# A change to a kernel

A Trainium2 kernel in Tile. Each change is traced through the code before it is run; then its result is given, and at the end why.

## The inputs

From the reference program:

~~~python
D_MODEL = 1024
BATCH = 1
SEQ = 1024
DEPTH = 1
CHUNK = 64
N_META = 16
ATTN_HEADS = 8
ATTN_HEAD_DIM = 64
ATTN_WIDTH = ATTN_HEADS * ATTN_HEAD_DIM
Q_BLOCK = 128
SSM_WIDTH = 512
SSM_GROUP = 16
SSM_GROUPS = SSM_WIDTH // SSM_GROUP
SSM_STATE = 64
D_FF = 2816
CONV_WIDTH = 3
RMS_EPS = 1e-6
SPLITS = (ATTN_WIDTH, 2 * ATTN_WIDTH, 3 * ATTN_WIDTH, 3 * ATTN_WIDTH + ATTN_HEADS,
          3 * ATTN_WIDTH + ATTN_HEADS + SSM_WIDTH)
IN_WIDTH = 3 * ATTN_WIDTH + ATTN_HEADS + SSM_WIDTH + 2 * D_MODEL
kernel_name = "hybrid_fox_s5_convffn_meta"
_drawn_inputs = setup_inputs
def setup_inputs(seed: int = 0) -> dict:
    key = jax.random.key(seed)
    ks = jax.random.split(key, 24)
    f32 = jnp.float32
    n = lambda k, shape, s: jax.random.normal(k, shape, f32) * s
    L = DEPTH
    log_dt = jax.random.uniform(ks[13], (L, SSM_GROUPS), f32, math.log(1e-3), math.log(1e-1))
    lam_im = jnp.broadcast_to(math.pi * jnp.arange(SSM_STATE, dtype=f32), (L, SSM_GROUPS, SSM_STATE))
    return {
        "x": jax.random.normal(ks[0], (BATCH, SEQ, D_MODEL), f32),
        "meta_tokens": n(ks[1], (N_META, D_MODEL), 1.0),
        "norm_mix_g": 1.0 + n(ks[2], (L, D_MODEL), 0.02),
        "w_in": n(ks[3], (L, D_MODEL, IN_WIDTH), D_MODEL ** -0.5),
        "b_forget": 2.0 + n(ks[4], (L, ATTN_HEADS), 0.5),
        "w_attn_out": n(ks[5], (L, ATTN_WIDTH, D_MODEL), ATTN_WIDTH ** -0.5),
        "ssm_lambda_re": -0.5 + n(ks[6], (L, SSM_GROUPS, SSM_STATE), 0.01),
        "ssm_lambda_im": lam_im + n(ks[7], (L, SSM_GROUPS, SSM_STATE), 0.01),
        "ssm_b_re": n(ks[8], (L, SSM_GROUPS, SSM_STATE, SSM_GROUP), (2 * SSM_GROUP) ** -0.5),
        "ssm_b_im": n(ks[9], (L, SSM_GROUPS, SSM_STATE, SSM_GROUP), (2 * SSM_GROUP) ** -0.5),
        "ssm_c_re": n(ks[10], (L, SSM_GROUPS, SSM_GROUP, SSM_STATE), SSM_STATE ** -0.5),
        "ssm_c_im": n(ks[11], (L, SSM_GROUPS, SSM_GROUP, SSM_STATE), SSM_STATE ** -0.5),
        "ssm_d": n(ks[12], (L, SSM_WIDTH), 1.0),
        "ssm_log_dt": log_dt,
        "w_glu": n(ks[14], (L, SSM_WIDTH, 2 * D_MODEL), SSM_WIDTH ** -0.5),
        "w_o": n(ks[15], (L, D_MODEL, D_MODEL), D_MODEL ** -0.5),
        "norm_ffn_g": 1.0 + n(ks[16], (L, D_MODEL), 0.02),
        "w_ffn_up": n(ks[17], (L, D_MODEL, 2 * D_FF), D_MODEL ** -0.5),
        "ffn_conv_w": n(ks[18], (L, CONV_WIDTH, 2 * D_FF), CONV_WIDTH ** -0.5),
        "ffn_conv_b": n(ks[19], (L, 2 * D_FF), 0.01),
        "w_ffn_down": n(ks[20], (L, D_FF, D_MODEL), D_FF ** -0.5),
        "norm_final_g": 1.0 + n(ks[21], (D_MODEL,), 0.02),
    }
def setup_inputs(seed=0):
    import zlib
    import numpy as np
    out = dict(_drawn_inputs(seed))
    spreads = {}
    factors = {'norm_mix_g': 6.29,
     'ssm_lambda_re': 8.0,
     'ssm_lambda_im': 2.953,
     'ssm_b_re': 4.144,
     'ssm_b_im': 4.179,
     'ssm_c_re': 4.199,
     'ssm_c_im': 4.172,
     'ssm_log_dt': 3.037,
     'norm_ffn_g': 4.012,
     'ffn_conv_b': 8.0,
     'norm_final_g': 2.747}
    for name, (base, spread) in spreads.items():
        noise = np.random.default_rng([zlib.crc32(name.encode()), seed]).standard_normal(out[name].shape)
        drawn = base * np.exp(spread * noise) if base else spread * noise
        out[name] = __import__('jax').numpy.asarray(drawn.astype(out[name].dtype))
    for name, factor in factors.items():
        out[name] = (out[name] * factor).astype(out[name].dtype)
    return out
~~~

## The kernel

This version passes the check below. Parts that the changes do not touch are left out, as marked.

~~~python
import math
from contextlib import ExitStack
import concourse.bass as bass
import concourse.tile as tile
from concourse import mybir
from concourse.masks import make_identity
from concourse._compat import with_exitstack
F = mybir.dt.float32
R = mybir.dt.float32r
I32 = mybir.dt.int32
BF = mybir.dt.bfloat16
AF = mybir.ActivationFunctionType
# ... lines 13 to 16 left out
P = 128
D = 1024
KD = D // P
META = 16
SEQ = 1024
L = META + SEQ
H = 8
DH = 64
AW = H * DH
SW = 512
G = 32
GC = 16
# ... lines 29 to 33 left out
LQ = L - T0
CH = 8
NCH = L // CH
GQ = G // 4
# ... lines 38 to 41 left out
TILES = [(0, META)] + [(META + P * i, P) for i in range(SEQ // P)]
# ... lines 43 to 45 left out
    def tile(self, shape, dtype, tag, **k):
        return self.tags.get(tag, self.rest).tile(shape, dtype, tag=tag, **k)
@with_exitstack
def block_kernel(ctx, tc, x, meta, xbt, x0t, g1t, w_q, w_k, w_v, w_f, w_u, w_g, b_f, w_ao, lam_d, bw_d, cw_d,
# ... lines 50 to 53 left out
    V, S, GP, PE, SY = nc.vector, nc.scalar, nc.gpsimd, nc.tensor, nc.sync
    def pool(stack, name, bufs=1, side=None, **k):
# ... lines 56 to 67 left out
        return pp.tile([P, 512], F, tag="mm", name="mm", bufs=3)
    def po_ps():
        return pp.tile([P, 512], F, tag="po", name="po", bufs=1)
# ... lines 71 to 76 left out
    def t_ps(name="tp"):
        return pp.tile([P, 512], F, tag="tp", name=name, bufs=2)
    ident = cp.tile([P, P], F, name="ident")
    make_identity(nc, ident)
    nhalf = cp.tile([P, 1], F, name="nhalf")
    one = cp.tile([P, 1], F, name="one")
# ... lines 83 to 88 left out
    o_d = dp.tile([AW, L], F, name="o_d")
# ... lines 90 to 107 left out
    def split_lo(eng, out_, src, hi):
        return eng.tensor_tensor(out_, src, hi.bitcast(F), ALU.subtract)
    late, n_act = [], [0]
    def lo_by_dma(lo, hi, src):
        S.activation(lo, hi.bitcast(F), AF.Copy, scale=-1.0)
        GP.dma_start(lo, src.bitcast(R), accum_op=ALU.add)
# ... lines 114 to 142 left out
        for _ in gen:
            pass
    def norm_factor(pl, src, n, bufs=10, sq=None, behind=None):
# ... lines 146 to 158 left out
        V.scalar_tensor_tensor(out=xs[:n], in0=src, scalar=rs[:n], in1=gB[:n], op0=ALU.mult, op1=ALU.mult)
    def to_feature(xs, n, dhi, dlo, col, bank=st_ps):
        los = []
        for hf in range(2):
            tp = bank()
# ... lines 164 to 171 left out
        return pp.tile([P, 512], F, tag="mm", name="mm", bufs=3)
    def seven(pl, A, B, kh, pieces, shift, top, bot):
# ... lines 174 to 176 left out
        st = []
# ... lines 178 to 207 left out
        for q in st:
# ... lines 209 to 218 left out
    def token_forms(k, whole, f, T):
# ... lines 220 to 228 left out
        for f_, t_ in zip((f3, f2, f1, f4), (T[2], T[1], T[0], T[3])):
            S.copy(t_[0], f_)
            split_lo(V, t_[1], f_, t_[0])
    turn = [0]
    def rot():
        turn[0] += 1
        return (t_ps, s_ps, t_ps, s_ps, po_ps)[turn[0] % 5]()
    xp = pool(ctx, "feat", side="left")
    xhi = xp.tile([P, KD, L], R, name="xhi")
    xlo = xp.tile([P, KD, L], R, name="xlo")
# ... lines 239 to 245 left out
    uraw = [wp.tile([P, 2, SW], F, tag="raw", name="uraw") for _ in range(2)]
    uraw += [sp.tile([P, 2, SW], F, tag="Tm", name="uraw", bufs=2) for _ in range(2)]
    uh = [wp.tile([P, 2, SW], R, tag=tag, name="uh") for tag in ("whi", "wlo") for _ in range(2)]
    xm = sp.tile([META, D], F, tag="tq", name="xm", bufs=3)
    xT = {0: [sp.tile([P, 4, UN], F, tag="tq", name="xa", bufs=3) for _ in range(2)]}
    g1T = n1.tile([P, KD], F, name="g1T")
    ld = S.dma_start(g1T, g1t)
    after(S.activation(nhalf, one, AF.Copy, scale=-0.5), ld)
    ssm_log, ssm_outs, ssm_loads, ssm_steps = ssm(tc, after, sp, sio, st_ps, ident, u_d, y_d, lam_d, bw_d, cw_d, d_sk, l_dt)
    queue = []
    def load(dst, src):
        queue.append(SY.dma_start(dst, src))
# ... lines 258 to 264 left out
    def load_block(b, tag):
        xT[b] = [sp.tile([P, 4, UBLK[b][1]], F, tag=tag, name="xT", bufs=2) for _ in range(2)]
# ... lines 267 to 270 left out
        tag, bufs = ("Gm", 2) if i in (5, 6) else ("sy", 3)
# ... lines 272 to 277 left out
    us2, ul2 = (sp.tile([P, 2, n, SW if n == 2 else NCH], dt, tag=tag, name=nm, bufs=1)
                for n, dt, tag, nm in ((CH, F, "pd", "usb"), (2, R, "pc", "ul")))
    ul = [sio.tile([P, 2, SW], R, tag="U", name="ul", bufs=2) for _ in range(2)] + [ul2[:, i] for i in range(2)]
    st_u = ExitStack()
    up = pool(st_u, "uproj", side="left")
    us = [up.tile([P, CH, NCH], F, tag="usb", name="usb", bufs=2) for _ in range(2)]
    us += [us2[:, i] for i in range(2)]
    def part(ps, m, k, t, n):
# ... lines 286 to 291 left out
    head = []
# ... lines 293 to 299 left out
    def factors(b):
        tp = t_ps()
        t0, n_ = UBLK[b]
        for i in TB[b]:
            t, n = TILES[i]
            rs = norm_factor(n1, place[i][:n], n, behind=head[0])
            rb = rbs[:n, i % 3]
            V.tensor_copy(rb, rs[:n].broadcast_to([n, P]))
            PE.transpose(tp[:, t - t0:t - t0 + n], rb, ident[:n, :n])
        S.copy(spread[b], tp[:, :n_])
# ... lines 310 to 321 left out
    def u_product(b, m):
        ps = mm_ps()
        for k in range(KD):
            part(ps, m, k, *UBLK[b])
# ... lines 326 to 329 left out
    first = [mm_ps() for _ in range(4)]
    for k0, n in FIRST:
        j, sl = k0 // 2, slice(k0 % 2, k0 % 2 + n)
        for k in range(k0, k0 + n):
            features(0, k)
        cp_ = S.copy(uh[j][:, sl], uraw[j][:, sl])
        split_lo(V, ul[j][:, sl], uraw[j][:, sl], uh[j][:, sl])
        for m in range(4):
            for k in range(k0, k0 + n):
                part(first[m], m, k, 0, UN)
    head.append(cp_)
# ... lines 341 to 354 left out
    for b in (2, 3):
        last = normed_features(b)[1]
        if b == 2:
            gate0 = [(sio if tag == "sy" else sp).tile([P, KD, P], dt, tag=tag, name="g0", bufs=n)
                     for dt, tag, n in ((F, "Tm", 2), (R, "sy", 3), (R, "Tm", 2))]
# ... lines 360 to 362 left out
        else:
            late.append(last)
        if b == 3:
            for q in (0, 1):
                factors(q)
            for q in (0, 1):
                cp_, last = normed_features(q)
            late.append(cp_)
# ... lines 371 to 373 left out
    for m in range(4):
        ub = us[m][:, :, :rs01.shape[1] // CH]
        after(V.tensor_tensor(ub, ub, by_chunks(rs01), ALU.mult), last)
# ... lines 377 to 382 left out
    next(ssm_steps)
    after(ssm_log[n_log], ready)
    ssm_in, ssm_out, ssm_chain = next(ssm_steps)
    chains = {}
    def begin(q):
        ssm_in(q)
        chains[q] = ssm_chain(q)
        next(chains[q])
# ... lines 391 to 397 left out
    wf = fp.tile([P, KD, 64], R, name="wf")
# ... lines 399 to 403 left out
    split_lo(GP, wf[:, :, 32:32 + H], fraw, wf[:, :, :H])
# ... lines 405 to 407 left out
    okeep = {}
    def gate_chunk(i, pl, tanh):
# ... lines 410 to 425 left out
        if tanh:
            GP.tensor_scalar(gs, gs, 0.5, 0.5, ALU.mult, ALU.add)
            if pl is not gp_ and i == KD - 1:
                okeep["g"] = gs
# ... lines 430 to 437 left out
    def advance(q):
        while n_gate[0] < BEHIND[q]:
            next(gates)
# ... lines 441 to 443 left out
    def forget():
# ... lines 445 to 447 left out
        for t, n in BLK:
# ... lines 449 to 452 left out
            for r, a in ((0, 0), (32, HL)):
                lo, up_ = max(t, a), min(t + n, a + HL)
                if lo < up_:
                    sl, ri = slice(lo - a, up_ - a), slice(r, r + H)
# ... lines 457 to 460 left out
    def forget_steps(fl_, fx, ct, behind):
        after(V.scalar_tensor_tensor(out=fx, in0=fl_, scalar=-1.0, in1=fl_, op0=ALU.mult, op1=ALU.max), behind)
        for k_ in (dict(func=AF.Exp, scale=-1.0), dict(func=AF.Ln, bias=one[:FR])):
# ... lines 464 to 467 left out
        V.scalar_tensor_tensor(out=fx, in0=fl_, scalar=0.0, in1=fx, op0=ALU.min, op1=ALU.subtract)
        V.tensor_tensor_scan(fl_, one[:FR].broadcast_to([FR, HL]), fx, 0.0, ALU.mult, ALU.add)
# ... lines 470 to 477 left out
    after(ssm_log[n_log], last)
    begin(1)
    for q in range(4):
        next(chains[q])
# ... lines 482 to 487 left out
        if q == 1:
            next(ssm_steps)
# ... lines 490 to 496 left out
    def qk_tiles(pr):
        return {n: qps[pr % 2].tile([P, L], R, tag=n, name=n) for n in ("q0", "q1", "k0", "k1", "kl")}
    def project_qk(pr, t_, between=None):
        order = [None]
        for w in range(2):
            whi, wlo = wchunk((w_q, w_k)[w][pr], KD, GP, act=pr == 0)
            for t, n in BLK:
                ps = mm_ps()
                yield from dense_steps(ps[:, :n], whi, wlo, xhi[:, :, t:t + n], xlo[:, :, t:t + n], KD)
                s_ = slice(t, t + n)
                p0, p1 = ps[:64, :n], ps[64:, :n]
                if w == 0:
                    S.copy(t_["q0"][:64, s_], p0)
                    S.copy(t_["q1"][64:, s_], p1)
                    split_lo(V, t_["q0"][64:, s_], p0, t_["q0"][:64, s_])
                    split_lo(V, t_["q1"][:64, s_], p1, t_["q1"][64:, s_])
                else:
                    c0 = S.copy(t_["k0"][:64, s_], p0)
                    if order[0] is not None:
                        after(c0, order[0])
                    after(S.copy(t_["k1"][64:, s_], p1), c0)
                    after(S.copy(t_["k0"][64:, s_], p0), c0)
                    c0 = S.copy(t_["k1"][:64, s_], p1)
                    if between is not None and t + n < L:
                        next(between)
                        order[0] = between.send(c0)
                    split_lo(V, t_["kl"][:64, s_], p0, t_["k0"][:64, s_])
                    split_lo(V, t_["kl"][64:, s_], p1, t_["k1"][64:, s_])
        if between is not None:
            next(between)
# ... lines 527 to 531 left out
    zs = [[pl.tile([P, 2, L], R, name=f"z{w}{r}") for w in "hl"] for r, pl in enumerate((zqa, zqc))]
    T3, T2, T1 = ([zqb.tile([P, 2, TH], R, name=f"z{i}{w}") for w in "hl"] for i in (3, 2, 1))
# ... lines 534 to 538 left out
    def load_z():
        zts = []
        for m in range(4):
# ... lines 542 to 546 left out
            zts.append(zt)
        def split_z(m):
# ... lines 549 to 551 left out
            cut = split_lo(V, zl, zts[m][:, :, :w_], zh)
# ... lines 553 to 556 left out
        def part(r, h_, k):
            return zts[2 * r + k][:, :, NC2 * h_:NC2 * h_ + NC2]
        T4 = zblock(0, 1)
        for k in range(2):
            fa, fb = (gz["cg"].tile([P, L], F, tag="cg", name="zf", bufs=2) for _ in range(2))
            f1, f2, f3, f4 = (fold(f_[:, TH * q:TH * q + TH]) for f_ in (fa, fb) for q in range(2))
            after(V.tensor_tensor(f1, part(0, 1, k), part(0, 0, k), ALU.subtract), ssm_log[-1])
            after(GP.tensor_tensor(f3, part(1, 1, k), part(0, 1, k), ALU.subtract), ssm_outs[7])
            V.tensor_tensor(f2, part(1, 1, k), f1, ALU.subtract)
            V.tensor_tensor(f4, part(1, 0, k), f2, ALU.subtract)
            for f_, t_ in zip((fa, fa, fb, fb), (T1, T2, T3, T4)):
                q = 0 if t_ is T1 or t_ is T3 else TH
                hi, lo = t_[0][:, k], t_[1][:, k]
                after(S.copy(hi, f_[:, q:q + TH]), ssm_outs[6])
                split_lo(V, lo, f_[:, q:q + TH], hi)
            last_z = split_z(2 + k)
        return T4, last_z
    def glu(i):
# ... lines 575 to 579 left out
        def split_q(src):
# ... lines 581 to 583 left out
            split_lo(GP if n_used[0] % 7 in (5, 6) else V, t_[:, 1], src, t_[:, 0])
# ... lines 585 to 595 left out
    def gate(i, gs, ms, cg, behind=None):
        for q in range(3):
            sl = slice(342 * q, 342 * q + 342)
            sg = S.activation(cg[:, sl], cg[:, sl], AF.Sigmoid)
            if behind is not None:
                after(sg, behind)
            GP.tensor_tensor(cg[:, sl], cg[:, sl], gs[:, sl], ALU.mult)
            last = V.tensor_tensor(ms[:, sl], ms[:, sl], cg[:, sl], ALU.mult)
        SY.dma_start(m_d[P * i:P * i + P], ms)
        return last
# ... lines 606 to 610 left out
    for q in range(4):
        t_ = wp.tile([P, 2, 2, 2, P], R, tag="wlo" if q % 2 else "whi", name="ops")
        slots += [t_[:, 0], t_[:, 1]]
    t_ = zp.tile([P, 2, 2, 2, P], R, name="ops")
# ... lines 615 to 622 left out
    vt = vp.tile([P, len(TILES), H, P], R, name="vt")
    GP.memset(vt[:, 0].bitcast(F), 0.0)
    st_wv = ExitStack()
    wvp = pool(st_wv, "wv", side="left")
    wvh = wvp.tile([P, KD, AW], R, name="wvh")
    wvl = wvp.tile([P, KD, AW], R, name="wvl")
    def value_weights(q):
# ... lines 630 to 636 left out
        sl = slice(2 * q, 2 * q + 2)
        cp_ = S.copy(wvh[:, sl], raw)
        split_lo(V, wvl[:, sl], raw, wvh[:, sl])
        return cp_
    def values():
# ... lines 642 to 646 left out
        ahead = {c: lead(mm_ps(), *TILES[c]) for c in (1, 2)}
        for c, (t, n) in [*enumerate(TILES)][1:] + [(0, TILES[0])]:
            ps = ahead.get(c) or mm_ps()
            o = ps[:n]
            if c == 0:
                stacked(ps, vstk, wvh, wvl)
                mv = wvp.tile([32 + META, AW], F, name="mv")
# ... lines 654 to 656 left out
                p3 = mv.rearrange("p (h d) -> p h d", d=DH)
                for r in (0, 32):
                    S.copy(vt[r:r + n, c, :, :DH], p3[r:r + n])
                    split_lo(V, vt[r:r + n, c, :, DH:], p3[r:r + n], vt[r:r + n, c, :, :DH])
                continue
            else:
                if c not in ahead:
# ... lines 664 to 666 left out
            p3 = o.rearrange("p (h d) -> p h d", d=DH)
            S.copy(vt[:n, c, :, :DH], p3)
            split_lo(V, vt[:n, c, :, DH:], p3, vt[:n, c, :, :DH])
    firsts = [value_weights(q) for q in range(4)]
    gate(*last_glu, behind=firsts[3])
    vstk = stack(wvp, 0, META)
# ... lines 673 to 678 left out
    qps.append(pool(st_k, "qkB", side="left"))
    ap = pool(st_a, "attn", side="left")
    tm = ap.tile([P, META + 256], R, name="tm")
    GP.memset(tm.bitcast(F), 0.0)
    KS = [META + P * c for c in range(len(TILES))]
    qzero = [[ap.tile([P, P], R, name=f"qz{e}{j}") for j in range(2)] for e in range(2)]
# ... lines 685 to 687 left out
    pinned, shared = [None], []
    def pin(inst):
        if pinned[0] is not None:
            after(inst, pinned[0])
        pinned[0] = inst
        return inst
    def scores(t_, e, c, fb):
        t, n = TILES[c]
        kc = KS[c]
        Qs, Ks = t_[f"q{e}"], t_[f"k{e}"]
        hr = slice(64 * e, 64 * e + 64)
        m_ = max(n, 32)
        dg = kc - n
        qz = qzero[e][c % 2]
        GP.tensor_copy(qz[hr, :m_], Qs[hr, t:t + m_].bitcast(F))
        fm = ap.tile([P, P], F, tag="fm", name="fm", bufs=2)
        GP.affine_select(out=fm[:n, :n], in_=fb[:n, dg:kc], pattern=[[-1, n]],
                         compare_op=ALU.is_ge, fill=-1e30, base=0, channel_multiplier=1)
        pt = shared.pop() if c == 1 else ap.tile([P, L], F, tag="pt", name="pt", bufs=4)
        if c == 0:
            shared.append(pt)
            pt = pt[:, L - META:]
        mx = ap.tile([P, 6], F, tag="mx", name="mx", bufs=4)
        low = 3e38
        nb = -(-kc // 512)
        w = -(-kc // nb // 8) * 8
        ns = 0
        for b in range(nb):
            a0, a1 = b * w, min(kc, b * w + w)
            ps = s_ps()
            pin(PE.matmul(ps[:m_, :a1 - a0], Qs[:, t:t + m_], Ks[:, a0:a1], start=True, stop=False))
            pin(PE.matmul(ps[:m_, :a1 - a0], qz[:, :m_], t_["kl"][:, a0:a1], start=False, stop=True))
            for lo, hi, src in ((a0, min(a1, dg), fb), (max(a0, dg), a1, None)):
                if hi <= lo:
                    continue
                s_ = fb[:n, lo:hi] if src is not None else fm[:n, lo - dg:hi - dg]
                V.tensor_tensor_reduce(out=pt[:n, lo:hi], in0=ps[:n, lo - a0:hi - a0], in1=s_, scale=-0.125,
                                       scalar=low, op0=ALU.add, op1=ALU.min, accum_out=mx[:n, ns:ns + 1])
                low = mx[:n, ns:ns + 1]
                ns += 1
        nm = mx[:, 4:]
        S.activation(pt[:n, :kc], pt[:n, :kc], AF.Exp, bias=low, scale=-1.0, accum_out=nm[:n, 0:1])
# ... lines 730 to 793 stand in the diff
    GAN = len(QBLK) * 3 * KD
    stream = iter(())
    quota = [0.0, 0.0]
    marks = []
    def take(n):
        for _ in range(n):
            mm = next(stream, None)
            if mm is not None:
                pin(mm)
    def fill(part):
        quota[0] += quota[1] * part
        n = int(quota[0])
        quota[0] -= n
        take(n)
    def chain_(*gens):
        for g_ in gens:
            yield from g_
    def o_block(k, h_):
        return w_o[512 * k:512 * k + 512, 512 * h_:512 * h_ + 512]
    def out_weight_sums(i, first):
        steps = [[(3, o_block(0, 0), False), (1, o_block(0, 1), False)],
                 [(3, o_block(0, 1), True), (1, o_block(1, 1), True)],
                 [(2, to_d[3], False)], [(2, o_block(1, 1), True)], [(5, to_d[2], False)], [(5, o_block(1, 0), True)]]
        for p, src, more in steps[i] if i < len(steps) else ():
            d_ = GP.dma_start(to_d[p], src, accum_op=ALU.add) if more else SY.dma_start(to_d[p], src)
            after(d_, first)
    NP = H // 2
    shapes = [((0, 1, 2) if c == 1 else (c, c + 1), e) for c in range(1, len(TILES), 2) for e in range(2)]
    units = [(pr, cs, e) for pr in range(NP) for cs, e in shapes]
    mm_n[1] = False
    tiles_of, fbs, pts_of, obs = {0: qk}, {}, {}, {}
    last_pair = NP - 1
    def fill_of(pr):
        gens, cnt = [], 0
        if pr < last_pair:
            tiles_of[pr + 1] = qk_tiles(pr + 1)
            gens.append(project_qk(pr + 1, tiles_of[pr + 1]))
            cnt += QKN
        for i in range(sum(GA[:pr]), sum(GA[:pr + 1])):
            gens.append(gate_chunk(i, ap, True))
            cnt += GAN
        return chain_(*gens), cnt
    def spare_tiles():
        spare = qk_tiles(last_pair + 1)
        okeep[last_pair] = (spare["q0"], spare["q1"])
        okeep[0] = (spare["k0"], spare["k1"])
        of = spare["kl"].bitcast(F)
        SY.dma_start(of, o_d[:P])
        S.copy(spare["k0"], of)
        split_lo(GP, spare["k1"], of, spare["k0"])
    def scores_of(u, which):
        if u >= len(units):
            return
        pr, cs, e = units[u]
        if which == 0 and cs[0] == 0:
            if e == 0 and pr == last_pair:
                spare_tiles()
            fb = ap.tile([P, L], F, tag="fb", name="fb", bufs=2)
            SY.dma_start(fb, f_d[2 * pr + e].partition_broadcast(P))
            fbs[pr, e] = fb
        pts_of.setdefault(u, [])
        for c in (cs[:-1] if which == 0 else cs[-1:]):
            pts_of[u].append(scores(tiles_of[pr], e, c, fbs[pr, e]))
    stream, cnt = fill_of(0)
    take(24)
    cnt -= 24
    for u, n in ((0, 14), (1, 14)):
        scores_of(u, 0)
        take(n // 2)
        if u == 0:
# ... lines 864 to 892 stand in the diff
        SY.dma_start(dbg["o_d"], o_d)
    mm_n[1] = True
    st_o = ExitStack()
    mp = pool(st_o, "merged", side="right")
    merged = [mp.tile([P, LQ], F, tag=f"mr{i}", name=f"mr{i}") for i in range(KD)]
    st_m = ExitStack()
    mg = pool(st_m, "mergein", side="left")
    for m in (1, 2):
        of = merged[KD - m]
        S.dma_start(of, o_d[P * m:P * m + P, T0:])
        okeep[m] = mg.tile([P, LQ], R, name=f"ohi{m}"), mg.tile([P, LQ], R, name=f"olo{m}")
        S.copy(okeep[m][0], of)
        split_lo(V, okeep[m][1], of, okeep[m][0])
    added = []
    def side_loads(i):
        ga = None
        if i < KD - 1:
            ga = mg.tile([P, LQ], F, tag="ga", name="ga", bufs=2)
            SY.dma_start(ga, g_d[P * i:P * i + P])
        ld = SY.dma_start(merged[i], m_d[P * i:P * i + P])
        if i > 2:
            after(ld, added[i - 3])
        return ga
    def flat(t_):
        return t_.rearrange("p k n -> p (k n)")
    MINUS = (1, 2, 3, 6)
    JOINS = {4: 0, 5: 1, 6: 3}
    own_w = {0: (0, 0), 4: (1, 0), 6: (1, 1)}
    featq = [[flat(t_)[:, 2048 * q + 512 * w:2048 * q + 512 * w + 512] for w in range(4)]
             for t_ in (xhi, xlo) for q in range(4)]
    slots_of = {0: featq[:4], 4: featq[4:], 5: featq[:4], 2: featq[4:], 3: featq[:4]}
    wr = {}
    def out_weights(p, q, pl, tag, bufs=2):
        t_ = pl.tile([P, 2, 512], F, tag=tag, name="wr", bufs=bufs)
        src = (o_block(*own_w[p]) if p in own_w else to_d[p])[256 * q:256 * q + 256]
        ld = SY.dma_start(t_, src.rearrange("(c p) d -> p c d", p=P))
        if p == 4:
            after(ld, added[2 + 2 * q])
        for i in range(2):
            wr[p, 2 * q + i] = t_[:, i], src[P * i:P * i + P]
    def out_forms(p, j):
        a11, a21, a12, a22 = (merged[4 * k + j][:, 2 + 512 * h_:514 + 512 * h_] for k in range(2) for h_ in range(2))
        sub, add = ALU.subtract, ALU.add
# ... lines 936 to 946 left out
        split_lo(GP if p in (0, 4, 5) else V, slot[1], a_, slot[0])
        b_, src = wr.pop((p, j))
        S.copy(slot[2], b_)
        if p in (0, 4):
            split_lo(V, slot[3], b_, slot[2])
# ... lines 952 to 954 left out
    for mm in gate_chunk(KD - 1, mg, True):
        tc.add_manual_dep(mm.ins, marks[-1].ins.name, mybir.DependencyInfo(
            mybir.DependencyClass.NoSync, mybir.DependencyReason.DATA), reason="reserve")
    os_ = [(m, *(o[:, -LQ:] for o in okeep[m])) for m in (0, 3, 1, 2)]
    for i in range(KD):
        ga = ga0 if i == 0 else side_loads(i)
        ga = ga if i < KD - 1 else okeep["g"]
# ... lines 962 to 965 left out
        for t, n in QBLK:
            ps = mm_ps()
            for m, oh, ol in os_:
                PE.matmul(ps[:, :n], whi[:, m, :], oh[:, t:t + n], start=(m == 0), stop=False)
                PE.matmul(ps[:, :n], whi[:, m, :], ol[:, t:t + n], start=False, stop=False)
                PE.matmul(ps[:, :n], wlo[:, m, :], oh[:, t:t + n], start=False, stop=(m == 2))
            V.tensor_tensor(ga[:, t:t + n], ps[:, :n], ga[:, t:t + n], ALU.mult)
        added.append(V.tensor_tensor(mi, mi, ga, ALU.add))
# ... lines 974 to 979 left out
    u2t = [n2.tile([P, 2, 512], F, tag="xs", name="u2", bufs=2) for _ in range(2)]
    u2 = [t_[:, i] for t_ in u2t for i in range(2)]
    hm = n2.tile([2, D], F, name="hm")
    mstk = n2.tile([P, 12, 64], R, name="mstk")
# ... lines 984 to 990 left out
    small = [sm_.tile([P, 4, 512], R, name=f"op{q}") for q in range(4)]
# ... lines 992 to 997 left out
    split_lo(GP, mstk[:, :, 32:34], md, mstk[:, :, :2])
    HALF = [slice(0, 512), slice(512, D)]
    def meta_product(ps, q, p, start=True, stop=True):
        for i, (_, _, bh, bl) in enumerate(slots_of[p]):
            PE.matmul(ps[:64], mstk[:, 4 * q + i], bh, start=start and i == 0, stop=False, skip_group_check=True)
            PE.matmul(ps[:64], mstk[:, 4 * q + i], bl, start=False, stop=stop and i == 3, skip_group_check=True)
# ... lines 1004 to 1007 left out
    SETS = ((m_ps, m_ps, m_ps, po_ps), (s_ps, t_ps, s_ps, t_ps))
    held = {}
    def out_product(p, t):
# ... lines 1011 to 1015 left out
        to = {0: u2[t], 1: bot[:, r_], 2: u2[t], 3: bot[:, r_], 4: top[:, l_], 5: bot[:, l_], 6: top[:, r_]}[p]
        ts_ = slice(P * t, P * t + P)
        for i, (ah, al, bh, bl) in enumerate(slots_of[p]):
            k_ = dict(skip_group_check=True)
# ... lines 1020 to 1029 left out
    def normed(c, dst, n):
# ... lines 1031 to 1037 left out
        to_feature(xs, n, xhi, xlo, TILES[c][0] if c else T0)
# ... lines 1039 to 1045 left out
    def ring():
        t_ = rp.tile([P, 2, KH, P], R, tag="sw", name="sw", bufs=8)
        return t_[:, 0], t_[:, 1]
    def split_q(src):
        hi, lo = ring()
        S.copy(hi, src)
        split_lo(V, lo, src, hi)
# ... lines 1053 to 1055 left out
    def glue(g_, v_, c):
        S.activation(g_, g_, AF.Silu)
        (V if c == NFF - 1 else GP).tensor_tensor(v_, v_, g_, ALU.mult)
# ... lines 1059 to 1069 left out
        GP.tensor_tensor(g_[:, l_], v_[:, r_], e_[:, l_], ALU.add)
        GP.tensor_tensor(e_[:, r_], v_[:, r_], e_[:, r_], ALU.subtract)
        GP.tensor_tensor(g_[:, r_], g_[:, l_], v_[:, l_], ALU.subtract)
        for p, t_ in ((1, e_[:, l_]), (2, g_[:, l_]), (3, e_[:, r_]), (6, g_[:, r_])):
# ... lines 1074 to 1079 left out
    def plain_steps(c, parts=(QBLK,), ws={}):
# ... lines 1081 to 1085 left out
        for part, (m, tag) in ((part, mt) for part in parts for mt in halves):
            if m not in ws:
                ws[m] = pair_weights(m)
            if part is parts[0]:
                res[tag] = conv_out(m, tag)
            w2, o = ws[m], res[tag]
            for t, n in part:
                w = min(n, SEQ - t)
                ps = mm_ps()
                sl = slice(T0 + t, T0 + t + w + 2)
# ... lines 1096 to 1100 left out
                o_ = o[:, t:t + w]
                S.activation(o_, ps[:, :w], AF.Identity, bias=cwc(3, m), scale=cwc(0, m))
                for j in (1, 2):
                    V.scalar_tensor_tensor(out=o_, in0=ps[:, j:w + j], scalar=cwc(j, m), in1=o_,
# ... lines 1105 to 1124 left out
    for p in (0, 4, 1, 5, 2, 3, 6):
# ... lines 1126 to 1137 left out
        if p == 0:
            xy = t_ps()
# ... lines 1140 to 1142 left out
        elif p == 4:
            xy = t_ps()
# ... lines 1145 to 1162 left out
    for t in range(4):
        next(first_pair)
# ... lines 1165 to 1173 left out
    T = [[tq.tile([P, KH, NH], R, name=f"t{i}{w}") for w in "hl"] for i in range(4)]
    sums = []
    def combine(a, b, op):
        f_ = rp.tile([P, KH, P], F, tag="sf", name="sf", bufs=2)
        sums.append(GP.tensor_tensor(f_, a, b, op))
# ... lines 1179 to 1207 left out
    def block_pair(c):
# ... lines 1209 to 1216 left out
        for h_, m, tag in ((hg, NFF + c, "og"), (hv, c, "ov")):
# ... lines 1218 to 1222 left out
            res.append(o)
# ... lines 1224 to 1233 left out
    small = [down1.tile([P, 4, 512], R, name=f"op{q}") for q in range(4)]
# ... lines 1235 to 1238 left out
    groups = [(8, 9), (7, 0, 1), (2, 3, 4), (5, 6, 10)]
    turn_of = {j: n for n, j in enumerate(j for grp in groups for j in grp)}
# ... lines 1241 to 1245 left out
    def behind(ld, j):
        if h_load and j in groups[1]:
            after(ld, h_load[-1])
    LAST = NFF // 2 - 1
    FROM = {0: (0, 0), 4: (1, 0), 5: (1, 1)}
    def load_form(p, j):
        t_ = dpool[turn_of[j] % 4 // 2].tile([P, 512], F, tag={0: "a00", 4: "a01", 1: "a10", 2: "a11", 5: "a00", 3: "a01", 6: "a10"}[p],
                                    name="ar", bufs=2)
# ... lines 1254 to 1259 left out
        behind(SY.dma_start(t_, src), j)
        return t_
    def load_pair(j):
        for k in range(2):
            c0 = P * (2 * j + k)
            for h_ in range(2):
                behind(SY.dma_start(raw_tile(j, k, h_), a_d[c0:c0 + P, 512 * h_:512 * h_ + 512]), j)
    def forms(p, j):
        b_ = down1.tile([P, 512], F, tag="w", name="wr", bufs=8)
        behind(SY.dma_start(b_, w_block(*own_w[p], j) if p in own_w else t_d[p][P * j:P * j + P]), j)
# ... lines 1270 to 1284 left out
        slot = ops.pop(0)
        eng = GP if p in (0, 4, 5) else V
        for q, src in ((0, a_), (2, b_)):
            hi = S.copy(slot[q], src)
            if first_copy and j in groups[0] and p >= 5:
                after(hi, first_copy[1])
            cut = split_lo(eng, slot[q + 1], src, slot[q])
            if first_add and eng is V and j in groups[0] and p > 2:
                after(cut, first_add[1 if p == 3 else 3])
            if eng is V and j in groups[-1] and p == 6:
# ... lines 1295 to 1298 left out
    def banks(g, p):
        if p in JOINS:
            return held[JOINS[p]]
        held[p] = [b() for b in SETS[(g + (p == 1 or p == 2 and g == len(groups) - 1)) % 2]]
# ... lines 1303 to 1315 left out
    LEFT, RIGHT = slice(0, 512), slice(512, D)
# ... lines 1317 to 1320 left out
    def store(c, cols, eng=SY, src=None):
        eng.dma_start(out[P * c:P * c + P, cols], hs[c][:, cols] if src is None else src)
# ... lines 1323 to 1331 left out
    def row_done(c, cols, evicted, more=False):
        s_, sq_ = square(c, cols)
        inst = evicted
        if squared and squared[0][0] != c:
            c1, s1 = squared.pop()
# ... lines 1337 to 1342 left out
            powered.append((c1, rs))
        if len(powered) > 1 and not more:
            right_half(*powered.pop(0), inst)
        squared.append((c, s_))
    def rows_end(c):
# ... lines 1348 to 1354 left out
        after(sc_, right_half(*powered.pop(0), va_))
        left_half(c, rs, S)
        store(c, RIGHT)
        right_half(*powered.pop(0), sc_)
    def product(g, p, slots, first, last):
# ... lines 1360 to 1362 left out
        parts = [(t, whole) for t in range(4)]
        if last and p in (3, 6):
            parts[3:] = [(3, (0, 288)), (3, (288, 224))]
# ... lines 1366 to 1368 left out
        for t, (c0, n) in parts:
            bk = held["end"] if last and p in (3, 6) and c0 else bks[t]
# ... lines 1371 to 1373 left out
            ts_ = slice(P * t, P * t + P)
            ps = bk[:, c0:c0 + n]
            for i, (ah, al, bh, bl) in enumerate(slots):
                k_ = dict(skip_group_check=True)
# ... lines 1378 to 1381 left out
            if first and p == 0:
                first_copy.append(S.copy(to, ps))
            elif first and p in (1, 5):
                S.activation(to, ps, AF.Copy, scale=-1.0 if p in MINUS else 1.0)
            else:
                first_add.append(V.tensor_tensor(to, to, ps, ALU.subtract if p in MINUS else ALU.add))
            if g == 2 and p == 3:
                GP.dma_start(bot, h_d[P * (4 + t):P * (4 + t) + P], accum_op=ALU.add)
            if last and p == 6:
                row_done(t, slice(512 + c0, 512 + c0 + n), first_add[-1], t == 3)
                if t == 3 and c0:
                    rows_end(t)
                continue
            if last and n == 288:
                continue
            if not last:
                continue
# ... lines 1399 to 1401 left out
            if p in (5, 3):
                after(add_square(*sums_.pop(0)), first_add[-1])
            if p == 4:
                sums_.append((t, square(t, l_)[0]))
            elif p == 5:
                sums_.append((4 + t, square(4 + t, l_)[0]))
# ... lines 1408 to 1411 left out
    ORDER = (0, 4, 1, 2, 5, 3, 6)
    items = [(g, p) for g in range(len(groups)) for p in ORDER]
    turns = items[:-len(ORDER)] + [(len(groups) - 1, p) for p in (0, 2, 4, 1, 5, 3, 6)]
    items[-len(ORDER):] = [(len(groups) - 1, p) for p in (0, 1, 2, 4, 5, 3, 6)]
# ... lines 1416 to 1450 left out
def ssm(tc, after, sp, sio, s_ps, ident, u_d, y_d, lam_d, bw_d, cw_d, d_sk, l_dt):
    nc = tc.nc
    V, S, GP, PE, SY = nc.vector, nc.scalar, nc.gpsimd, nc.tensor, nc.sync
# ... lines 1454 to 1460 left out
        log.append(V.scalar_tensor_tensor(out=o, in0=a, scalar=c, in1=b, op0=op0, op1=op1))
    bufs = dict(Gm=2, Tm=2, Wi=2, U=2, tq=3, sy=3, wr=2, wi=2, dt8=1, ta=1, tb=1, pc=1, pd=1, dg=1)
# ... lines 1463 to 1477 left out
    def rest():
# ... lines 1479 to 1503 left out
        def both(t_, shape):
# ... lines 1505 to 1519 left out
        a, th = ath[:, 0], ath[:, 1]
# ... lines 1521 to 1529 left out
        cs, t1 = sm(W2), sm(W)
# ... lines 1531 to 1551 left out
        pr, pi = pw[:, 0], pw[:, 1]
# ... lines 1553 to 1568 left out
        for _ in range(3):
# ... lines 1570 to 1637 left out
        def output_tables(qt, pl=None):
            g0, bcx, bcp = views(qt)
            Gm = pl.tile([P, GQ, CH + 1, GC], F, tag="Gm", name="Gm", bufs=1) if pl else big("Gm", [P, GQ, CH + 1, GC])
            tm = big("tq", [P, GQ, CH + 1, GC], "tm")
# ... lines 1642 to 1675 left out
        def chain(qt):
# ... lines 1677 to 1716 left out
            _, Gm, Tm = state.pop(qt)
# ... lines 1718 to 1758 left out
def kernel(**inputs):
# ... lines 1760 to 1766 left out
    for name, a in _laid_out(**inputs).items():
        a = _np.ascontiguousarray(a)
        arrays[f"in_{name}_dram"] = a
        args.append(nc.dram_tensor(f"in_{name}_dram", a.shape, _mybir.dt.from_np(a.dtype), kind="ExternalInput").ap())
    for i, (shape, dtype) in enumerate(_OUTS):
        dt = _mybir.dt.from_np(_np.dtype(dtype))
        args.append(nc.dram_tensor(f"out_{i}_dram", shape, dt, kind="ExternalOutput").ap())
# ... lines 1774 to 1777 left out
~~~

## The check

Each version is built for the chip and then run in the instruction-level simulator with its race detector on. The run must end, and the outputs must be finite and agree with the reference within bounds. A version can fail by a data race, a semaphore race, a deadlock, NaN or inf, wrong values, a read of memory that it has not written, or a refusal by the build. The simulator fills memory that was never written with NaN and refuses most reads of bytes that still belong to an earlier tile. Tile gives a tile its slot at its first write; tiles of one tag take their slots in the order in which the code first writes them, while other ready work may be reordered; a deadlock over slots is found when the kernel is built.

## Change 1, to the kernel above

~~~diff
--- before.py
+++ after.py
@@ -730,64 +730,79 @@
         V.reciprocal(nm[:n, 1:2], nm[:n, 0:1])
         GP.tensor_scalar(pt[:n, :kc], pt[:n, :kc], nm[:n, 1:2], 1.0, ALU.mult, ALU.mult)
         return pt
-    def pv(h, cs, pts, ob, ahead, behind):
-        e = h % 2
+    def steps_of(u):
+        pr, cs, e = units[u]
+        h, pts = 2 * pr + e, pts_of[u]
         off = 0 if cs[0] else META
         cs, main = (cs[1:], pts[1:]) if off else (cs, pts)
         w = off + 256
-        po = po_ps()
         groups = [(j, j + 1) for j in range(1, cs[-1], 2)]
+        bank = []
         def order(grp):
             return grp[::-1] if grp[-1] > cs[0] else grp
-        def meta_keys():
+        def meta_turns():
             tp = t_ps()
-            o = 0
-            for p_ in pts:
-                n = P if p_ in main else META
-                pin(PE.transpose(tp[:META, o:o + n], p_[:n, :META], ident[:n, :n]))
-                o += n
-            S.copy(tm[:META, :w], tp[:META, :w])
-            split_lo(V, tm[32:32 + META, :w], tp[:META, :w], tm[:META, :w])
-        def turn(grp):
-            tp = t_ps()
-            z = 0
-            for gi, kk in enumerate(order(grp)):
-                for ci, p_ in enumerate(main):
-                    k0 = TILES[kk][0]
-                    o = (2 * gi + ci) * P
-                    if kk > cs[ci]:
-                        z = o + P
-                        continue
-                    pin(PE.transpose(tp[:, o:o + P], p_[:, k0:k0 + P], ident))
-            th = ap.tile([P, 512], R, tag="th", name="th", bufs=2)
-            tl = ap.tile([P, 512], R, tag="tl", name="tl", bufs=2)
-            S.copy(th[:, z:], tp[:, z:])
-            split_lo(V, tl[:, z:], tp[:, z:], th[:, z:])
-            return th, tl
-        part = 1 / (1 + len(groups))
-        meta_keys()
-        nxt = turn(groups[0])
-        ahead()
-        fill(part)
-        marks.append(pin(PE.matmul(po[:, :w], vt[:, 0, h, :], tm[:, :w], start=True, stop=False,
-                                   skip_group_check=True)))
-        for g_, grp in enumerate(groups):
-            th, tl = nxt
-            if g_ + 1 < len(groups):
-                nxt = turn(groups[g_ + 1])
+            def one(p_, o, n):
+                return lambda: PE.transpose(tp[:META, o:o + n], p_[:n, :META], ident[:n, :n])
+            def split():
+                S.copy(tm[:META, :w], tp[:META, :w])
+                split_lo(V, tm[32:32 + META, :w], tp[:META, :w], tm[:META, :w])
+            head = [one(pts[0], 0, META)] if off else []
+            return head + [one(p_, off + P * ci, P) for ci, p_ in enumerate(main)], split
+        def meta_products():
+            bank.append(po_ps())
+            return [lambda: PE.matmul(bank[0][:, :w], vt[:, 0, h, :], tm[:, :w], start=True, stop=False,
+                                      skip_group_check=True)]
+        def of(grp):
+            parts = []
+            def turns():
+                tp = t_ps()
+                todo, z = [], 0
+                for gi, kk in enumerate(order(grp)):
+                    for ci, p_ in enumerate(main):
+                        o, k0 = (2 * gi + ci) * P, TILES[kk][0]
+                        if kk > cs[ci]:
+                            z = o + P
+                        else:
+                            todo.append(lambda o=o, p_=p_, k0=k0: PE.transpose(tp[:, o:o + P], p_[:, k0:k0 + P],
+                                                                               ident))
+                def split():
+                    th = ap.tile([P, 512], R, tag="th", name="th", bufs=2)
+                    tl = ap.tile([P, 512], R, tag="tl", name="tl", bufs=2)
+                    S.copy(th[:, z:], tp[:, z:])
+                    split_lo(V, tl[:, z:], tp[:, z:], th[:, z:])
+                    parts.extend((th, tl))
+                return todo, split
+            def products():
+                th, tl = parts
+                low, high = [], []
+                for gi, kk in enumerate(order(grp)):
+                    q0 = P if kk > cs[0] else 0
+                    a, b = off + q0, slice(gi * 256 + q0, gi * 256 + 256)
+                    last = grp == groups[-1] and gi == 1
+                    low.append(lambda kk=kk, a=a, b=b: PE.matmul(
+                        bank[0][:DH, a:w], vt[:, kk, h, :DH], tl[:, b], start=False, stop=False,
+                        skip_group_check=True))
+                    high.append(lambda kk=kk, a=a, b=b, last=last: PE.matmul(
+                        bank[0][:, a:w], vt[:, kk, h, :], th[:, b], start=False, stop=last, skip_group_check=True))
+                return low + high
+            return turns, products
+        def evict():
+            ob = obs[cs[-1]]
+            o_ = ob[64 * e:64 * e + 64, :w]
+            S.copy(o_, bank[0][64:, :w])
+            V.tensor_tensor(o_, bank[0][:64, :w], o_, ALU.add)
+            if e == 0:
+                return
+            t = TILES[cs[0]][0] - off
+            if pr == last_pair:
+                oh, ol = okeep[pr]
+                S.copy(oh[:, t:t + w], ob[:, :w])
+                split_lo(V, ol[:, t:t + w], ob[:, :w], oh[:, t:t + w])
             else:
-                behind()
-            fill(part)
-            for gi, kk in enumerate(order(grp)):
-                last = kk == order(groups[-1])[-1]
-                q0 = P if kk > cs[0] else 0
-                for t_ in (th, tl):
-                    mk = pin(PE.matmul(po[:, off + q0:w], vt[:, kk, h, :], t_[:, gi * 256 + q0:gi * 256 + 256],
-                                       start=False, stop=last and t_ is tl, skip_group_check=True))
-            marks.append(mk)
-        o_ = ob[64 * e:64 * e + 64, :w]
-        S.copy(o_, po[64:, :w])
-        V.tensor_tensor(o_, po[:64, :w], o_, ALU.add)
+                SY.dma_start(o_d[P * pr:P * pr + P, t:t + w], ob[:, :w])
+        return [(u, t_, p_, evict if k == len(groups) else None)
+                for k, (t_, p_) in enumerate([(meta_turns, meta_products)] + [of(g_) for g_ in groups])]
     GA = [2, 1, 1, 3]
     UW = {2: 1.2, 4: 1.0, 6: 0.95, 8: 0.9}
     QKN = 2 * len(BLK) * 3 * KD
@@ -864,29 +879,60 @@
             scores_of(u, 1)
         take(n - n // 2)
         cnt -= n
-    for u, (pr, cs, e) in enumerate(units):
-        if cs[0] == 0 and e == 0:
-            if pr:
-                stream, cnt = fill_of(pr)
-            weight = sum(2 * UW[x] for x in UW)
-            quota[0] = 0.0
-        quota[1] = cnt * UW[cs[-1]] / weight
-        if 0 < pr < 3 and e == 0:
-            out_weight_sums(4 * (pr - 1) + (cs[-1] - 2) // 2, marks[-1])
-        if e == 0:
-            obs[cs] = ap.tile([P, META + 256], F, tag="ob", name="ob", bufs=1)
-        pv(2 * pr + e, cs, pts_of.pop(u), obs[cs], lambda: scores_of(u + 1, 1), lambda: scores_of(u + 2, 0))
-        if e == 1:
-            t, w = TILES[cs[0]][0], sum(TILES[c][1] for c in cs)
-            if pr == last_pair:
-                oh, ol = okeep[pr]
-                S.copy(oh[:, t:t + w], obs[cs][:, :w])
-                split_lo(V, ol[:, t:t + w], obs[cs][:, :w], oh[:, t:t + w])
-            else:
-                SY.dma_start(o_d[P * pr:P * pr + P, t:t + w], obs[cs][:, :w])
-        if (cs, e) == shapes[-1]:
-            for mm in stream:
-                pin(mm)
+    n_steps = [1 + cs[-1] // 2 for _, cs, _ in units]
+    ends = [sum(n_steps[:u + 1]) - 1 for u in range(len(units))]
+    steps = {}
+    def turns(k):
+        if k > ends[-1]:
+            return [], None
+        if k not in steps:
+            u = next(u for u, last in enumerate(ends) if k <= last)
+            for n, st in enumerate(steps_of(u)):
+                steps[ends[u] - n_steps[u] + 1 + n] = st
+        return steps[k][1]()
+    def ahead(k):
+        for which in range(2):
+            if k + 2 - which in ends:
+                scores_of(ends.index(k + 2 - which) + 2, which)
+    for k in range(2):
+        todo, split = turns(k)
+        for t_ in todo:
+            pin(t_())
+        split()
+    ahead(-1)
+    for k in range(ends[-1] + 1):
+        u, _, products, evict = steps[k]
+        pr, cs, e = units[u]
+        if u == 0 or k == ends[u - 1] + 1:
+            if cs[0] == 0 and e == 0:
+                if pr:
+                    for mm in stream:
+                        pin(mm)
+                    stream, cnt = fill_of(pr)
+                weight = sum(2 * UW[x] for x in UW)
+                quota[0] = 0.0
+            quota[1] = cnt * UW[cs[-1]] / weight
+            if 0 < pr < 3 and e == 0:
+                out_weight_sums(4 * (pr - 1) + (cs[-1] - 2) // 2, marks[-1])
+            if e == 0:
+                obs[cs[-1]] = ap.tile([P, META + 256], F, tag="ob", name="ob", bufs=1)
+        todo, split = turns(k + 2)
+        mul = products()
+        if len(mul) > 1:
+            both = [mk for n in range(4) for mk in (todo[n:n + 1] + mul[n:n + 1])]
+        else:
+            both = todo + mul
+        for mk in both:
+            mk = pin(mk())
+        marks.append(mk)
+        if split:
+            split()
+        if evict:
+            evict()
+        ahead(k)
+        fill(1 / n_steps[u])
+    for mm in stream:
+        pin(mm)
     st_a.close()
     st_v.close()
     if "o_d" in dbg:
~~~

### Trace

1. Diff, in order.
- Hunk 1 replaces `pv` by `steps_of(u)`. It touches PSUM tags "tp" (2) and "po" (1), the tile `tm`, tags "th" and "tl" (2 each), and `ob`. The `tl` product is narrowed to `bank[0][:DH, a:w]` with `vt[:, kk, h, :DH]`. Eviction and the `o_d`/`okeep` stores move inside.
- Hunk 2 replaces the unit loop by a flat step loop. Transposes of step k+2 are interleaved with the products of step k. `ahead(k)` now issues the score work, `obs` is keyed by `cs[-1]`, and the stream is drained at the start of a pair.
- The loop header `for u, n in ((0, 14), (1, 14)):` and `if u == 0:` stand outside both hunks and are unchanged.

2. Step numbering. `TILES` has 9 entries, so `shapes` gives (0,1,2), (3,4), (5,6), (7,8), each for e=0 and e=1. `n_steps = 1 + cs[-1] // 2` gives 2,2,3,3,4,4,5,5 per pair. `groups` for cs[-1]=2 is [(1,2)], for 4 it is [(1,2),(3,4)], and for 8 it has four entries. With the meta step the counts agree. `ends` starts 1, 3, 6, 9, 13, 17, 22, 27.

3. Does `tm`, a single tile, get overwritten before it is read? Unit 0's meta product is k=0 and unit 1's meta step is 2. At k=0, `turns(2)` makes transposes, `both = todo + mul` issues them and then the product reading `tm`, and only after that does `split()` write `tm`. For longer units the rewrite comes later still. Tile tracks this WAR, so the order holds.

4. Are two "th" slots enough? The prologue fills one for step 1. Step 2 is a meta step with none. At k=4 (meta of unit 2, product only), `turns(6)` fills step 6 while step 5 is held. At k=5 `turns(7)` is a meta step. At k=10 (meta of unit 4) steps 11 and 12 are live. At k=11, step 13's tile is created in `split()` after step 11's products have been issued, leaving 12 and 13. Two live slots is the maximum. The "tp" bank is taken in `turns` and read in the same iteration's `split()`, so two are enough.

5. "po" has one bank. `meta_products` takes it at a unit's first step; `evict` of the previous unit ran at that unit's last step, before the next iteration. The two `evict` reads go through S and V on one bank, which Tile serializes. No cycle appears.

6. Is the narrowed low product legal? Output is partitions 0 to 63, stationary has 64 columns, and moving `tl[:, b]` has width 256-q0 against a:w, which is off+256-off-q0: equal. `vt[..., DH:]` holds the low half of the value, so only the low-by-low product is dropped, a tiny term. The opening matmul with `start=True` covers all 128 partitions and columns 0 to w, so its bits are set for later accumulation, as the Trainium skill's PSUM page describes per quadrant and column. Harmless.

7. Who fills `pts_of[u]` before `steps_of(u)` reads it? The preamble calls `scores_of(0, 0)`, then under `if u == 0:` `scores_of(0, 1)`, then `scores_of(1, 0)` only. `scores_of` with which=0 takes `cs[:-1]`, so unit 1 has c=0 and c=1, while c=2 needs `scores_of(1, 1)`. The old code got it from `lambda: scores_of(u + 1, 1)` in unit 0. In the new code only `ahead` calls `scores_of`: `scores_of(ends.index(k + 2 - which) + 2, which)`. The smallest index is 0, so the smallest unit is 2. At k=-1, which=0 gives 1, in `ends`, hence unit 2; which=1 gives 0, not in `ends`. At k=0, which=0 gives 2, no; which=1 gives 1, hence `scores_of(2, 1)`. No call ever reaches unit 1 with which=1.

8. Follow it. At k=0, `turns(2)` finds u=1 and runs `steps_of(1)`. `pts_of[1]` has two entries. cs[0]=0, so off=16, cs becomes (1,2), `main = pts[1:]` has one entry, and w=272. `meta_turns` lists `one(pts[0], 0, META)` and `one(p_, 16, P)`: columns 0 to 16 and 16 to 144 of `tp`. Then `split` does `S.copy(tm[:META, :w], tp[:META, :w])` over columns 0 to 272. Columns 144 to 272 of this tile have no writer. Python raises nothing: slices and lists are all valid.

9. What do those bytes hold? The "tp" slots have served many earlier tiles, such as `factors` and the two prologue turns, so the bytes belong to an earlier tile and the simulator refuses the read. Never-written bytes would be the same class. The same gap recurs in step 3: order is (2,1), ci=0 gives z=128 for kk=2 and a transpose at 256 for kk=1. Columns 128 to 256 and 384 to 512 go unwritten, yet `tp[:, z:]` reads 128 to 512.

10. Do later units suffer too? Unit 2: which=0 at k=-1, which=1 at k=0, and its meta transposes at k=2. Unit 3: ends[1]=3, so k=1 and k=2, before its use at k=5. Unit 8: ends[6]=22, so k=20 and 21. These are complete; only unit 1 is short.

11. Could slots lock up before that? "pt" has 4. Unit 0 uses two (c=0 and c=1 share one) and unit 1 one. At k=-1 unit 2 adds one, after unit 0's transposes have been issued. That fits, so no deadlock comes before the read.

12. Score tiles of the next pair: `scores_of(8, 0)` comes at k=20, with about 6.66/8.1 of the quota spent. The projection generator is first in the stream, so most of it is issued; `BLK` is left out, so its exact count is not formed. `spare_tiles` comes at ends[22]-2, after pair 2's last scores at ends[21]-1. `obs` with one "ob" slot: e=1's evict precedes the next e=0 tile. Nothing here comes earlier than step 8.

13. Weighing. The missing scores for unit 1, tile c=2, are certain on every schedule, and the first consumer is the ScalarE copy into `tm`. Wrong values or NaN would follow only if that read were allowed. The forecast is that the build ends and the simulator refuses the read of `tp` columns 144 to 272, which still belong to an earlier tile.

Verdict before the run: it reads memory that it has not written, or goes out of bounds (chance of passing: 4 in 100).

### Result

The version read memory that it had not written, or went out of bounds.

~~~text
RuntimeError: Attempt to read data for psum tensor tp_4365 (id: 166) accessed memory that's potentially conflicting with
  - tp_4335 (line 78, id: 163)
~~~

## Trying a fix

Steps 7 to 9 found it: `tp_4365` (id 166) is read where its second main tile was never transposed, over bytes of `tp_4335` (id 163), allocated at line 78. A repair must supply `scores_of(1, 1)` before `steps_of(1)`; the preamble keeps tile order and leaves `ahead` alone.

~~~diff
--- before.py
+++ after.py
@@ -876,6 +876,5 @@
         scores_of(u, 0)
         take(n // 2)
-        if u == 0:
-            scores_of(u, 1)
+        scores_of(u, 1)
         take(n - n // 2)
         cnt -= n
~~~

Unit 1 now has three score tiles, so its meta step writes columns 0 to 272 and step 3 writes from column 128 on. Units 0 and 1 fill all four "pt" slots; `ahead(-1)` asks for a fifth only after `turns(0)` and `turns(1)` have issued unit 0's last reads. Later units keep that pattern. The remaining risk is the next pair's projection, about 82 percent into the quota, and left-out code. Chance of passing: 84 in 100.

The patched version passed the check.

The run confirms that scoring unit 1's last tile is enough for the check; the patched version was not run on a chip. The patch cures the fault: `meta_turns` now writes all 272 columns it reads. The call could also stand between `turns(1)` and `ahead(-1)`, by the code; that place was not run. The projection risk did not show.

## Why change 1 failed

The rule is that each unit's score tiles must all be in `pts_of[u]` before `steps_of(u)` builds its transposes, because `w` is set from the unit's shape and not from what was scored. Before the change, unit 0's call of `pv` supplied unit 1's last tile through `lambda: scores_of(u + 1, 1)`.

A chip would be harmed too: by the code, stale PSUM columns would enter `tm` as probabilities, and tile 2 of head 1 would have no scores of its own.

The trace in hindsight. The forecast was right. Step 7 decided it, and steps 8 and 9 carried it to the columns that are read.

Recounted and holding: ends 1, 3, 6, 9, 13, 17, 22, 27; the quota 6.66 of 8.1; step 3's gaps at 128 to 256 and 384 to 512.

Step 12 leaned on the unprinted `BLK` for the projection count. The first result settles only that the build made a program and that the read was refused; the message names no unit, so that it was the meta step's copy is likely. The patched version passing in the simulator supports the "pt", "th" and "ob" slots of steps 4, 11 and 12, and the narrowed low product of step 6 stayed within the check's bounds there.

To carry over. When a software pipeline's lookahead is rewritten with a fixed unit offset, list which producer call serves each of the first units and check that the preamble covers every unit below the offset, both halves of it.
